# Two-layer sequence model: gated convolution and pooling, then gated linear recurrence

A Trainium2 kernel in Tile, and a series of changes to it. Each change is traced through the code, then its result is given.

The kernel keeps activations transposed, with channels on partitions, and forms each weight matmul from a high and a low F32R part by three TensorE products accumulated in PSUM. Weight blocks arrive through `w_get` in the fixed order of `stream`, by DMA on the sync queue, and are split by ScalarE (`hi`) and VectorE (`lo`) into tags of two slots (the `xr` blocks go to tag "h" and the `rg` blocks to tag "p"). The work after each projection is a Python generator. `flow.tick` steps every live generator once per two matmul groups, and the 31 convolution taps per channel block wait in `flow.back` until `fill` or a later call emits them. The body is written under `tc.manual_schedule()`, so the written order fixes each engine's order, and Tile adds the semaphores and hands out slots.

## The inputs

The reference program's inputs, by name, type and shape:

~~~text
x: float32 [1, 1024, 1024]
norm_even: float32 [1, 1024]
w_in_even: float32 [1, 1024, 5120]
conv_a_w: float32 [1, 31, 1024]
conv_a_b: float32 [1, 1024]
ln_a_g: float32 [1, 1024]
ln_a_b: float32 [1, 1024]
pool_w: float32 [1, 4, 256, 256]
pool_b: float32 [1, 4, 256]
pool_scale: float32 [1, 1024]
w_out_even: float32 [1, 2048, 1024]
norm_odd: float32 [1, 1024]
w_in_odd: float32 [1, 1024, 3072]
conv_c_w: float32 [1, 4, 1536]
conv_c_b: float32 [1, 1536]
w_rg: float32 [1, 12, 128, 128]
b_rg: float32 [1, 1536]
w_ig: float32 [1, 12, 128, 128]
b_ig: float32 [1, 1536]
lru_lambda: float32 [1, 1536]
w_out_odd: float32 [1, 1536, 1024]
final_norm: float32 [1024]
~~~

## The kernel

This version passes the check below.

~~~python
from collections import deque
from contextlib import ExitStack
import concourse.bass as bass
import concourse.tile as tile
from concourse import mybir
from concourse.masks import make_identity
from concourse._compat import with_exitstack
F32 = mybir.dt.float32
F32R = mybir.dt.float32r
AF = mybir.ActivationFunctionType
ALU = mybir.AluOpType
P = 128
T = 1024
D = 1024
H = 512
NK = D // P
NT = T // P
NL = 12
CONV_K = 31
WINS = (2, 4, 8, 16)
EPS_RMS = 1e-6
EPS_LN = 1e-5
MM_US = 0.2155
TICK = 2
class Flow:
    def __init__(self, nc):
        self.nc = nc
        self.pe = 0.0
        self.dve = 0.0
        self.live = []
        self.done = set()
        self.back = deque()
        self.groups = 0
        self.busy = False
    def spawn(self, gen, delay=0):
        def body():
            for _ in range(delay):
                yield
            yield from gen
        g = body()
        self.live.append(g)
        return g
    def step(self, g):
        try:
            next(g)
        except StopIteration:
            self.live.remove(g)
            self.done.add(id(g))
    def need(self, g):
        while any(g is x for x in self.live):
            self.step(g)
    def fill(self, all_=False):
        while self.back and (all_ or self.dve < self.pe):
            self.back.popleft()()
    def tick(self):
        if self.busy:
            return
        self.busy = True
        for g in list(self.live):
            if any(g is x for x in self.live):
                self.step(g)
        self.fill()
        self.busy = False
    def mm(self, cols):
        self.pe += MM_US * cols / 512
    def group(self):
        if self.busy:
            return
        self.groups += 1
        if self.groups % TICK == 0:
            self.tick()
class Vec:
    def __init__(self, flow, eng):
        self.flow, self.eng = flow, eng
    def __getattr__(self, name):
        f = getattr(self.eng, name)
        def call(**kw):
            n = 1
            for s in kw["out"].shape[1:]:
                n *= s
            us = 0.07 + n / 960 * (0.62 if name in ("tensor_scalar", "tensor_copy") else 1.0)
            self.flow.dve = max(self.flow.dve, self.flow.pe - 2.0) + us
            return f(**kw)
        return call
@with_exitstack
def kernel_body(
    ctx: ExitStack,
    tc: tile.TileContext,
    x, norm_even, w_in_even, conv_a_w, conv_a_b, ln_a_g, ln_a_b, pool_w, pool_b, pool_scale,
    w_out_even, norm_odd, w_in_odd, conv_c_w, conv_c_b, w_rg, b_rg, w_ig, b_ig, lru_lambda,
    w_out_odd, final_norm, out,
):
    nc = tc.nc
    flow = Flow(nc)
    act, dve = nc.scalar, Vec(flow, nc.vector)
    spawn, need = flow.spawn, flow.need
    x, out = x[0], out[0]
    w_in_even, w_out_even, pool_w = w_in_even[0], w_out_even[0], pool_w[0]
    w_in_odd, w_out_odd = w_in_odd[0], w_out_odd[0]
    w_rg, w_ig = w_rg[0], w_ig[0]
    const = ctx.enter_context(tc.tile_pool(name="const", bufs=1))
    main = ctx.enter_context(tc.tile_pool(name="main", bufs=1))
    wpool = ctx.enter_context(tc.tile_pool(name="wpool", bufs=2))
    psum = ctx.enter_context(tc.tile_pool(name="psum", bufs=4, space=bass.MemoryType.PSUM))
    dram = ctx.enter_context(tc.tile_pool(name="dram", bufs=1, space=bass.MemoryType.DRAM))
    ctx.enter_context(tc.manual_schedule())
    def h_tile(name, dt=F32):
        return main.tile([P, T], dt, tag="h", bufs=16, name=name)
    def y_tile(name, dt=F32):
        return main.tile([P, T], dt, tag="y", bufs=16, name=name)
    def t_tile(name, dt=F32, shape=(P, T)):
        return main.tile(list(shape), dt, tag="t", bufs=9, name=name)
    def p_tile(name, dt=F32):
        return main.tile([P, T + 16], dt, tag="p", bufs=3, name=name)
    def new_ps(name):
        return psum.tile([P, T], F32, tag="ps", name=name)
    def f32(ap):
        return ap.bitcast(F32)
    def qs(q):
        return slice(q * H, (q + 1) * H)
    def blk(j):
        return slice(j * P, (j + 1) * P)
    def halves(hi, lo):
        return [(hi[:, qs(q)], lo[:, qs(q)]) for q in range(2)]
    def split(src, hi, lo):
        act.copy(out=hi, in_=src)
        yield
        dve.tensor_tensor(out=lo, in0=src, in1=f32(hi), op=ALU.subtract)
    def mm(ps, a, b, start, stop):
        nc.tensor.matmul(out=ps, lhsT=a, rhs=b, start=start, stop=stop)
        flow.mm(b.shape[-1])
    def mm3(ps, a, b, start, stop):
        mm(ps, a[0], b[0], start, False)
        mm(ps, a[1], b[0], False, False)
        mm(ps, a[0], b[1], False, stop)
        flow.group()
    def transpose(ps, src, idn):
        nc.tensor.transpose(out=ps, in_=src, identity=idn)
        flow.mm(256)
    stream = []
    def ask(name, src, a, b, where="w"):
        stream.append((name, src, a, b, where))
    def col_block(w, col):
        return w[:, col:col + P].rearrange("(k p) n -> p k n", p=P)
    def row_block(w, row, n, cols):
        return w[row:row + n * P, cols].rearrange("(k p) n -> p k n", p=P)
    PASSES = ((0, 1, 2), (3, 4, 5), (6, 7))
    def plan():
        order_a = []
        for g in range(4):
            i, j = 2 * g, 2 * g + 1
            order_a += [("glu", i), ("val", i), ("glu", j), ("val", j), ("bv", i), ("bv", j),
                        ("bg", i), ("pool", g), ("bg", j)]
        order_a += [("ag", i) for i in range(NK)]
        base = {"val": 0, "glu": D, "ag": 2 * D, "bv": 3 * D, "bg": 4 * D}
        for kind, i in order_a:
            if kind == "pool":
                ask(f"pw{i}", [pool_w[i].rearrange("(k p) e -> p k e", p=P)], 2, 256)
            else:
                ask(f"{kind}{i}", [col_block(w_in_even, base[kind] + i * P)], NK, P)
        for dts in PASSES:
            for k in range(0, 16, 2):
                row = k * P + D if k < 8 else (k - 8) * P
                ask(f"wo{dts[0]}_{k}", [row_block(w_out_even, row, 2, slice(dts[0] * P, (dts[-1] + 1) * P))],
                    2, len(dts) * P)
                if 2 <= k < 2 + 2 * len(dts):
                    d = dts[k // 2 - 1]
                    ask(f"xr{d}", [x[:, blk(d)].rearrange("(j p) n -> p j n", p=P)], NT, P, "h")
        order_c = [("X", 0), ("X", 1), ("X", 2), ("R", 0), ("G", 0), ("R", 1)]
        for i in range(3, NL):
            order_c += [("X", i), ("G", i - 2), ("R", i - 1)]
        order_c += [("G", NL - 2), ("R", NL - 1), ("G", NL - 1)]
        for kind, i in order_c:
            if kind == "R":
                if i % 2 == 0:
                    ask(f"rg{i}", [w[i:i + 2].rearrange("a p n -> p a n") for w in (w_rg, w_ig)], 4, P, "p")
            else:
                ask(f"{kind}{i}", [col_block(w_in_odd, i * P + (NL * P if kind == "G" else 0))], NK, P)
        for dh in range(2):
            for k in range(0, NL, 2):
                ask(f"wf{dh}_{k}", [row_block(w_out_odd, k * P, 2, qs(dh))], 2, H)
        return order_a, order_c
    order_a, order_c = plan()
    w_state = {"next": 0, "loaded": 0}
    w_raw, w_view, w_gen = {}, {}, {}
    def w_load(n):
        name, srcs, a, b, where = stream[n]
        raw = wpool.tile([P, T], F32, tag="w_raw", name=f"{name}_raw")
        v = raw[:, :a * b].rearrange("p (a b) -> p a b", a=a)
        m = a // len(srcs)
        for s, src in enumerate(srcs):
            nc.sync.dma_start(out=v[:, s * m:(s + 1) * m, :], in_=src)
        w_raw[n] = raw
    def w_split(n):
        name, srcs, a, b, where = stream[n]
        raw = w_raw.pop(n)
        if where == "w":
            hi = wpool.tile([P, T], F32R, tag="w_hi", name=f"{name}_hi")
            lo = wpool.tile([P, T], F32R, tag="w_lo", name=f"{name}_lo")
        elif where == "h":
            hi, lo = h_tile(f"{name}_hi", F32R), h_tile(f"{name}_lo", F32R)
        else:
            both = p_tile(f"{name}_hl", F32R)
            hi, lo = both[:, :a * b], both[:, a * b:2 * a * b]
        w_view[n] = [t[:, :a * b].rearrange("p (a b) -> p a b", a=a) for t in (hi, lo)]
        yield from split(raw[:, :a * b], hi[:, :a * b], lo[:, :a * b])
    def w_ahead(n):
        while w_state["loaded"] < min(n, len(stream)):
            w_load(w_state["loaded"])
            w_state["loaded"] += 1
    def w_get(name):
        n = w_state["next"]
        assert stream[n][0] == name, (stream[n][0], name)
        w_state["next"] += 1
        w_ahead(n + 1)
        if n not in w_gen:
            w_gen[n] = spawn(w_split(n))
        need(w_gen[n])
        w_ahead(n + 2)
        if n + 1 < len(stream):
            w_gen[n + 1] = spawn(w_split(n + 1))
            flow.step(w_gen[n + 1])
        w_ahead(n + 3)
        return w_view.pop(n)
    ident = const.tile([P, P], F32, name="ident")
    make_identity(nc, ident)
    ident_r = const.tile([P, P], F32R, name="ident_r")
    ones_r = const.tile([P, P], F32R, name="ones_r")
    ones = t_tile("ones", shape=(P, P))
    nc.vector.memset(ones, 1.0)
    dve.tensor_copy(out=ident_r, in_=ident)
    dve.tensor_copy(out=ones_r, in_=ones)
    inv_pos = const.tile([P, 16], F32, name="inv_pos")
    for j in range(16):
        nc.gpsimd.memset(inv_pos[:, j:j + 1], 1.0 / (j + 1))
    V_NE, V_CB, V_LG, V_LB, V_PB, V_PS, V_NO = range(7)
    vecs = [norm_even, conv_a_b, ln_a_g, ln_a_b, pool_b.rearrange("o g c -> o (g c)"), pool_scale, norm_odd]
    U_W, U_CB, U_BR, U_BI, U_LAM = 0, 4, 5, 6, 7
    NU = 8
    vec = const.tile([P, 7 * NK], F32, name="vec")
    cw = const.tile([P, CONV_K * NK], F32, name="cw")
    vec2 = const.tile([P, NU * NL], F32, name="vec2")
    psb = const.tile([P, NK], F32, name="psb")
    sp8 = const.tile([P, 2, NL], F32, name="sp8")
    def col(v, k):
        return vec[:, v * NK + k:v * NK + k + 1]
    def col2(u, i):
        return vec2[:, u * NL + i:u * NL + i + 1]
    def rstd_small(ms, n, eps, name):
        v = const.tile([P, n], F32, name=f"{name}_v")
        r = const.tile([P, n], F32, name=f"{name}_r")
        q = const.tile([P, n], F32, name=f"{name}_q")
        dve.tensor_scalar(out=v, in0=ms, scalar1=1.0 / D, scalar2=eps, op0=ALU.mult, op1=ALU.add)
        act.activation(out=q, in_=v, func=AF.Sqrt)
        dve.reciprocal(out=r, in_=q)
        dve.tensor_tensor(out=q, in0=r, in1=r, op=ALU.mult)
        dve.tensor_tensor(out=q, in0=q, in1=v, op=ALU.mult)
        dve.tensor_scalar(out=q, in0=q, scalar1=-0.5, scalar2=1.5, op0=ALU.mult, op1=ALU.add)
        dve.tensor_tensor(out=r, in0=r, in1=q, op=ALU.mult)
        return r
    hT = [halves(h_tile(f"h{k}H", F32R), h_tile(f"h{k}L", F32R)) for k in range(NK)]
    rows = y_tile("rows")[:, :H].rearrange("p (s c) -> p s c", s=4)
    xs = [t_tile(f"x{j}") for j in range(NT)]
    def load_x(j):
        nc.sync.dma_start(out=xs[j], in_=x[blk(j), :])
    def load_vec(i):
        nc.sync.dma_start(out=rows[i * NK:(i + 1) * NK, 0, :], in_=vecs[i][0].rearrange("(k p) -> k p", p=P))
    load_x(0)
    load_x(1)
    load_vec(0)
    load_x(2)
    load_x(3)
    w_ahead(1)
    load_x(4)
    load_x(5)
    for i in range(1, 7):
        load_vec(i)
    load_x(6)
    load_x(7)
    w_ahead(2)
    cwr = conv_a_w[0].rearrange("s (k p) -> (s k) p", p=P)
    nc.sync.dma_start(out=rows[:124, 1, :], in_=cwr[:124])
    nc.sync.dma_start(out=rows[:124, 2, :], in_=cwr[124:])
    nc.sync.dma_start(out=rows[:4 * NL, 3, :], in_=conv_c_w[0].rearrange("s (k p) -> (s k) p", p=P))
    for i, v in enumerate((conv_c_b, b_rg, b_ig, lru_lambda)):
        nc.sync.dma_start(out=rows[(4 + i) * NL:(5 + i) * NL, 3, :], in_=v[0].rearrange("(k p) -> k p", p=P))
    ss = const.tile([P, NT], F32, name="ss")
    def x_norm(q):
        for j in range(4 * q, 4 * q + 4):
            junk = y_tile(f"junk{j}")
            act.activation(out=junk, in_=xs[j], func=AF.Square, accum_out=ss[:, j:j + 1])
        rs = rstd_small(ss[:, 4 * q:4 * q + 4], 4, EPS_RMS, f"rsx{q}")
        for j in range(4):
            dve.tensor_scalar(out=xs[4 * q + j], in0=xs[4 * q + j], scalar1=rs[:, j:j + 1],
                              scalar2=None, op0=ALU.mult)
    def x_turn(q, k2):
        ps = new_ps(f"tx{q}{k2}")
        for k in (2 * k2, 2 * k2 + 1):
            pk = ps[:, qs(k % 2)]
            for j in range(4):
                transpose(pk[:, blk(j)], xs[4 * q + j][:, blk(k)], ident)
            hi, lo = hT[k][q]
            act.activation(out=hi, in_=pk, func=AF.Copy, scale=col(V_NE, k))
            dve.scalar_tensor_tensor(out=lo, in0=pk, scalar=col(V_NE, k), in1=f32(hi), op0=ALU.mult,
                                     op1=ALU.subtract)
    x_norm(0)
    pv = new_ps("pv")
    transpose(pv[:, :NK], rows[:NK, 0, :], ident[:NK, :NK])
    act.copy(out=vec[:, :NK], in_=pv[:, :NK])
    for k2 in range(4):
        x_turn(0, k2)
    wg0 = w_get("glu0")
    x_norm(1)
    def vecs_turn():
        pv = new_ps("pv2")
        transpose(pv[:, 0:7 * NK], rows[:7 * NK, 0, :], ident[:7 * NK, :7 * NK])
        transpose(pv[:, P:P + 124], rows[:124, 1, :], ident[:124, :124])
        transpose(pv[:, 2 * P:2 * P + 124], rows[:124, 2, :], ident[:124, :124])
        transpose(pv[:, 3 * P:3 * P + NU * NL], rows[:NU * NL, 3, :], ident[:NU * NL, :NU * NL])
        act.copy(out=vec[:, NK:], in_=pv[:, NK:7 * NK])
        act.copy(out=cw[:, :124], in_=pv[:, P:P + 124])
        act.copy(out=cw[:, 124:], in_=pv[:, 2 * P:2 * P + 124])
        act.copy(out=vec2, in_=pv[:, 3 * P:3 * P + NU * NL])
        dve.tensor_tensor(out=psb, in0=vec[:, V_PB * NK:(V_PB + 1) * NK],
                          in1=vec[:, V_PS * NK:(V_PS + 1) * NK], op=ALU.mult)
    def proj_half(ps, wh, wl, q):
        for k in range(NK):
            mm3(ps[:, qs(q)], (wh[:, k, :], wl[:, k, :]), hT[k][q], k == 0, k == NK - 1)
    def proj(name):
        wh, wl = w_get(name)
        ps = new_ps(f"{name}_ps")
        for q in range(2):
            proj_half(ps, wh, wl, q)
        return ps
    gate_d = dram.tile([NK, P, T], F32, name="gate_d")
    c = [None] * NK
    yb = [None] * NK
    us = [None] * NK
    sg_glu = [None] * NK
    dd = [None] * NK
    sbg = [None] * NK
    ssum = const.tile([P, T], F32, name="ssum") if False else None
    lnsum = []
    def conv_op(i, s):
        def emit():
            w = cw[:, (CONV_K - 1 - s) * NK + i:(CONV_K - 1 - s) * NK + i + 1]
            if s == 0:
                c[i] = y_tile(f"c{i}")
                dve.tensor_scalar(out=c[i], in0=us[i], scalar1=w, scalar2=col(V_CB, i),
                                  op0=ALU.mult, op1=ALU.add)
            else:
                dve.scalar_tensor_tensor(out=c[i][:, s:], in0=us[i][:, :T - s], scalar=w,
                                         in1=c[i][:, s:], op0=ALU.mult, op1=ALU.add)
        return emit
    def post_glu(i, ps):
        sg_glu[i] = t_tile(f"sg{i}")
        act.activation(out=sg_glu[i], in_=ps, func=AF.Sigmoid)
        yield
    def post_val(i, ps):
        us[i] = t_tile(f"u{i}")
        dve.tensor_tensor(out=us[i], in0=ps, in1=sg_glu[i], op=ALU.mult)
        mine = [conv_op(i, s) for s in range(CONV_K)]
        if i % 2 == 0:
            flow.back.extend(mine)
        else:
            other = [flow.back.pop() for _ in range(min(len(flow.back), CONV_K))][::-1]
            both = []
            for n in range(max(len(mine), len(other))):
                both += other[n:n + 1] + mine[n:n + 1]
            flow.back.extend(both)
        yield
    def post_bv(i, ps, w):
        vp = p_tile(f"vp{i}")
        nc.gpsimd.memset(vp[:, 0:16], 0.0)
        act.copy(out=vp[:, 16:], in_=ps)
        yield
        cur, sh = vp, 1
        while sh < w:
            nx = p_tile(f"dbl{i}_{sh}")
            lo = 16 if 2 * sh == w else 2 * sh - 1
            dve.tensor_tensor(out=nx[:, lo:], in0=cur[:, lo:], in1=cur[:, lo - sh:T + 16 - sh], op=ALU.add)
            cur, sh = nx, 2 * sh
        head = slice(16, 15 + w)
        dve.tensor_tensor(out=cur[:, head], in0=cur[:, head], in1=inv_pos[:, :w - 1], op=ALU.mult)
        dve.tensor_tensor(out=cur[:, head], in0=cur[:, head], in1=vp[:, head], op=ALU.subtract)
        dve.scalar_tensor_tensor(out=cur[:, 15 + w:], in0=cur[:, 15 + w:], scalar=1.0 / w,
                                 in1=vp[:, 15 + w:], op0=ALU.mult, op1=ALU.subtract)
        yield
        yield
        dh, dl = t_tile(f"dh{i}", F32R), t_tile(f"dl{i}", F32R)
        dd[i] = halves(dh, dl)
        yield from split(cur[:, 16:], dh, dl)
    def post_bg(i, ps):
        sbg[i] = t_tile(f"sbg{i}")
        act.activation(out=sbg[i], in_=ps, func=AF.Silu)
        if i % 2 == 1:
            yield
            dve.tensor_tensor(out=yb[i], in0=yb[i], in1=sbg[i], op=ALU.mult)
        yield
    def post_pool(i, ps):
        yb[i] = y_tile(f"yb{i}")
        act.activation(out=yb[i], in_=ps, func=AF.Identity, scale=col(V_PS, i), bias=psb[:, i:i + 1])
        if i % 2 == 0:
            yield
            dve.tensor_tensor(out=yb[i], in0=yb[i], in1=sbg[i], op=ALU.mult)
        yield
    def post_ag(i, ps):
        sg = t_tile(f"sag{i}")
        act.activation(out=sg, in_=ps, func=AF.Silu)
        yield
        nc.scalar.dma_start(out=gate_d[i], in_=sg)
    bv_gen = [None] * NK
    glu_gen = [None] * NK
    bg_gen = [None] * NK
    pool_gen = [None] * NK
    for kind, i in order_a:
        if kind == "glu" and i == 0:
            ps = new_ps("glu0_ps")
            proj_half(ps, *wg0, 0)
            for k2 in range(4):
                x_turn(1, k2)
            proj_half(ps, *wg0, 1)
            vecs_turn()
            glu_gen[0] = spawn(post_glu(0, ps))
        elif kind == "glu":
            glu_gen[i] = spawn(post_glu(i, proj(f"glu{i}")))
        elif kind == "val":
            ps = proj(f"val{i}")
            need(glu_gen[i])
            spawn(post_val(i, ps))
        elif kind == "bv":
            bv_gen[i] = spawn(post_bv(i, proj(f"bv{i}"), WINS[i // 2]))
        elif kind == "bg":
            ps = proj(f"bg{i}")
            if i % 2 == 1:
                need(pool_gen[i])
            bg_gen[i] = spawn(post_bg(i, ps))
        elif kind == "pool":
            idx = (2 * i, 2 * i + 1)
            pwh, pwl = w_get(f"pw{i}")
            for j in idx:
                need(bv_gen[j])
            for e, j in enumerate(idx):
                ps = new_ps(f"pool{j}")
                for q in range(2):
                    for k in range(2):
                        mm3(ps[:, qs(q)], (pwh[:, k, blk(e)], pwl[:, k, blk(e)]), dd[2 * i + k][q],
                            k == 0, k == 1)
                if e == 0:
                    need(bg_gen[j])
                pool_gen[j] = spawn(post_pool(j, ps))
        else:
            spawn(post_ag(i, proj(f"ag{i}")))
    for g in list(flow.live):
        if not any(g is w for w in w_gen.values()):
            need(g)
    flow.fill(all_=True)
    h1_d = dram.tile([T, D], F32, name="h1_d")
    def small_sum(ps, sh, sl):
        for j in range(NT):
            o = ps[:, 2 * j:2 * j + 2]
            mm(o, sh[:, blk(j)], ones_r[:, :2], True, False)
            mm(o, sl[:, blk(j)], ones_r[:, :2], False, True)
        return ps[:, :2 * NT].rearrange("p (j two) -> p j two", two=2)[:, :, 0]
    def over_part(ps, sh, sl):
        for q in range(2):
            mm(ps[:, qs(q)], ones_r, sh[:, qs(q)], True, False)
            mm(ps[:, qs(q)], ones_r, sl[:, qs(q)], False, True)
    def spread_rstd(total, eps, name, alloc, dst):
        sh, sl = alloc(f"{name}_sh", F32R), alloc(f"{name}_sl", F32R)
        yield from split(total, sh, sl)
        yield
        yield
        ps = new_ps(f"{name}_sum")
        ms = small_sum(ps, sh, sl)
        yield
        r = rstd_small(ms, NT, eps, name)
        dg = alloc(f"{name}_dg")
        dve.tensor_tensor(out=dg.rearrange("p (j t) -> p j t", j=NT),
                          in0=ident.unsqueeze(1).to_broadcast([P, NT, P]),
                          in1=r.unsqueeze(2).to_broadcast([P, NT, P]), op=ALU.mult)
        yield
        yield
        dh, dl = alloc(f"{name}_dh", F32R), alloc(f"{name}_dl", F32R)
        yield from split(dg, dh, dl)
        yield
        yield
        ps = new_ps(f"{name}_bc")
        over_part(ps, dh, dl)
        yield
        act.copy(out=dst, in_=ps)
        yield
    ya_ready = [False] * NK
    def layer_norm():
        ssum = h_tile("lnsum")
        for i in range(1, NK):
            dve.tensor_tensor(out=ssum, in0=c[0] if i == 1 else ssum, in1=c[i], op=ALU.add)
            yield
        sh, sl = h_tile("ln_sh", F32R), h_tile("ln_sl", F32R)
        yield from split(ssum, sh, sl)
        yield
        yield
        ps = new_ps("mean")
        over_part(ps, sh, sl)
        yield
        mu = h_tile("mu")
        act.activation(out=mu, in_=ps, func=AF.Copy, scale=1.0 / D)
        yield
        yield
        qsum = h_tile("lnq")
        sq = None
        for i in range(NK):
            dve.tensor_tensor(out=c[i], in0=c[i], in1=mu, op=ALU.subtract)
            if i >= 2:
                dve.tensor_tensor(out=qsum, in0=qsum, in1=sq, op=ALU.add)
            sq = qsum if i == 0 else h_tile(f"lnsq{i}")
            act.activation(out=sq, in_=c[i], func=AF.Square)
            yield
        dve.tensor_tensor(out=qsum, in0=qsum, in1=sq, op=ALU.add)
        yield
        rstd = h_tile("ln_rstd")
        yield from spread_rstd(qsum, EPS_LN, "ln", h_tile, rstd)
        yield
        sg, ag = [None] * NK, [None] * NK
        for i in range(NK + 2):
            if i < NK:
                ag[i] = h_tile(f"agr{i}")
                nc.sync.dma_start(out=ag[i], in_=gate_d[i])
                dve.tensor_tensor(out=c[i], in0=c[i], in1=rstd, op=ALU.mult)
            if 1 <= i <= NK:
                sg[i - 1] = h_tile(f"lns{i - 1}")
                act.activation(out=sg[i - 1], in_=c[i - 1], func=AF.Silu, scale=col(V_LG, i - 1),
                               bias=col(V_LB, i - 1))
            if i >= 2:
                dve.tensor_tensor(out=c[i - 2], in0=sg[i - 2], in1=ag[i - 2], op=ALU.mult)
                ya_ready[i - 2] = True
            yield
    ln = spawn(layer_norm())
    ys = yb + c
    hT2 = [None] * NK
    qs1 = [None]
    def post_h1(d, ps):
        raw = t_tile(f"h1_{d}")
        g = col(V_NO, d)
        hT2[d] = halves(h_tile(f"k{d}H", F32R), h_tile(f"k{d}L", F32R))
        for q in range(2):
            act.copy(out=raw[:, qs(q)], in_=ps[:, qs(q)])
            act.activation(out=hT2[d][q][0], in_=raw[:, qs(q)], func=AF.Copy, scale=g)
            dve.scalar_tensor_tensor(out=hT2[d][q][1], in0=raw[:, qs(q)], scalar=g,
                                     in1=f32(hT2[d][q][0]), op0=ALU.mult, op1=ALU.subtract)
        if d == 0:
            qs1[0] = t_tile("h1q")
            act.activation(out=qs1[0], in_=raw, func=AF.Square)
            sq = None
        else:
            sq = t_tile(f"h1sq{d}")
            act.activation(out=sq, in_=raw, func=AF.Square)
        yield
        if d > 0:
            dve.tensor_tensor(out=qs1[0], in0=qs1[0], in1=sq, op=ALU.add)
        yield
        yield
        tp = new_ps(f"h1t{d}")
        for j in range(NT):
            transpose(tp[:, blk(j)], raw[:, blk(j)], ident)
        yield
        yield
        hn = t_tile(f"h1n{d}")
        act.copy(out=hn, in_=tp)
        yield
        nc.scalar.dma_start(out=h1_d[:, blk(d)].rearrange("(j p) n -> p j n", p=P),
                            in_=hn.rearrange("p (j n) -> p j n", j=NT))
    def y_split(p, k):
        hi, lo = t_tile(f"yh{p}_{k}", F32R), t_tile(f"yl{p}_{k}", F32R)
        sv[p, k] = halves(hi, lo)
        yield from split(ys[k], hi, lo)
    sv, sgen = {}, {}
    seq = [(p, k) for p in range(3) for k in range(16)]
    def want(n):
        if n >= len(seq) or n in sgen:
            return
        p, k = seq[n]
        if k >= 8:
            while not ya_ready[k - 8]:
                flow.step(ln)
        sgen[n] = spawn(y_split(p, k))
    h1_gen = [None] * NK
    want(0)
    for p, dts in enumerate(PASSES):
        pss = {d: new_ps(f"o{d}") for d in dts}
        wv = {}
        def go(k, d):
            s = blk(d - dts[0])
            for q in range(2):
                mm3(pss[d][:, qs(q)], (wv[k][0][:, s], wv[k][1][:, s]), sv[p, k][q], k == 0, k == 15)
        for k in range(16):
            n = 16 * p + k
            want(n)
            need(sgen[n])
            if k % 2 == 0:
                hi, lo = w_get(f"wo{dts[0]}_{k}")
                wv[k], wv[k + 1] = [(hi[:, kk, :], lo[:, kk, :]) for kk in range(2)]
            if k == 14:
                continue
            if k < 15:
                for j, d in enumerate(dts):
                    go(k, d)
                    if j == 0 and k != 7:
                        want(n + 1)
                if k == 7:
                    want(n + 1)
                if k % 2 == 0 and 2 <= k < 2 + 2 * len(dts):
                    d = dts[k // 2 - 1]
                    xh, xl = w_get(f"xr{d}")
                    for j in range(NT):
                        mm(pss[d][:, blk(j)], xh[:, j, :], ident_r, False, False)
                        mm(pss[d][:, blk(j)], xl[:, j, :], ident_r, False, False)
            else:
                for d in dts:
                    go(14, d)
                    if d == dts[0]:
                        want(n + 1)
                    go(15, d)
                    h1_gen[d] = spawn(post_h1(d, pss[d]))
    bc = [None]
    def norm_odd_gen():
        need(h1_gen[NK - 1])
        bc[0] = t_tile("rstd1")
        yield from spread_rstd(qs1[0], EPS_RMS, "h1", t_tile, bc[0])
    def softplus8():
        lam = vec2[:, U_LAM * NL:(U_LAM + 1) * NL]
        la, e, s, s2, pl = [const.tile([P, NL], F32, name=f"sp_{n}") for n in range(5)]
        act.activation(out=la, in_=lam, func=AF.Abs)
        act.activation(out=e, in_=la, func=AF.Exp, scale=-1.0)
        yield
        dve.tensor_scalar(out=s, in0=e, scalar1=2.0, scalar2=None, op0=ALU.add)
        dve.reciprocal(out=s, in_=s)
        dve.tensor_tensor(out=s, in0=s, in1=e, op=ALU.mult)
        dve.tensor_tensor(out=s2, in0=s, in1=s, op=ALU.mult)
        dve.tensor_scalar(out=pl, in0=s2, scalar1=1.0 / 17, scalar2=1.0 / 15, op0=ALU.mult, op1=ALU.add)
        for n in (13, 11, 9, 7, 5, 3, 1):
            dve.tensor_tensor(out=pl, in0=pl, in1=s2, op=ALU.mult)
            dve.tensor_scalar(out=pl, in0=pl, scalar1=1.0 / n, scalar2=None, op0=ALU.add)
        dve.tensor_tensor(out=pl, in0=pl, in1=s, op=ALU.mult)
        dve.tensor_scalar(out=la, in0=lam, scalar1=-1.0, scalar2=0.0, op0=ALU.mult, op1=ALU.max)
        dve.tensor_scalar(out=la, in0=la, scalar1=8.0, scalar2=None, op0=ALU.mult)
        dve.tensor_scalar(out=pl, in0=pl, scalar1=16.0, scalar2=None, op0=ALU.mult)
        dve.tensor_tensor(out=sp8[:, 0, :], in0=pl, in1=la, op=ALU.add)
        dve.tensor_scalar(out=sp8[:, 1, :], in0=sp8[:, 0, :], scalar1=-1.0, scalar2=None, op0=ALU.mult)
        yield
    hs = [None] * NL
    xc = [None] * NL
    xcs = [None] * NL
    rgw = [None] * NL
    def post_x(i, ps):
        xr = p_tile(f"xr{i}")
        nc.gpsimd.memset(xr[:, 0:4], 0.0)
        dve.tensor_tensor(out=xr[:, 4:T + 4], in0=ps, in1=bc[0], op=ALU.mult)
        yield
        xc[i] = t_tile(f"xc{i}")
        act.activation(out=xc[i], in_=xr[:, 4:T + 4], func=AF.Identity, scale=col2(U_W + 3, i),
                       bias=col2(U_CB, i))
        yield
        for s in range(1, 4):
            dve.scalar_tensor_tensor(out=xc[i], in0=xr[:, 4 - s:T + 4 - s], scalar=col2(U_W + 3 - s, i),
                                     in1=xc[i], op0=ALU.mult, op1=ALU.add)
        yield
        yield
        xh, xl = t_tile(f"xch{i}", F32R), t_tile(f"xcl{i}", F32R)
        xcs[i] = halves(xh, xl)
        yield from split(xc[i], xh, xl)
    def post_r(i, pss):
        gates = []
        for h in range(2):
            gt = y_tile(f"ri{i}{h}")
            act.activation(out=gt, in_=pss[h], func=AF.Sigmoid, bias=col2(U_BR + h, i))
            gates.append(gt)
        r, ig = gates
        yield
        dve.tensor_tensor(out=xc[i], in0=ig, in1=xc[i], op=ALU.mult)
        a, m = ig, t_tile(f"m{i}")
        act.activation(out=a, in_=r, func=AF.Exp, scale=sp8[:, 1, i:i + 1])
        act.activation(out=r, in_=r, func=AF.Tanh, scale=sp8[:, 0, i:i + 1])
        act.activation(out=m, in_=a, func=AF.Square)
        yield
        yield
        dve.scalar_tensor_tensor(out=m, in0=m, scalar=1.0, in1=r, op0=ALU.add, op1=ALU.mult)
        yield
        act.activation(out=m, in_=m, func=AF.Sqrt)
        yield
        dve.tensor_tensor(out=m, in0=m, in1=xc[i], op=ALU.mult)
        hs[i] = y_tile(f"hs{i}")
        dve.tensor_tensor_scan(out=hs[i], data0=a, data1=m, initial=0.0, op0=ALU.mult, op1=ALU.add)
        yield
    def post_g(i, ps):
        gt = t_tile(f"gt{i}")
        dve.tensor_tensor(out=gt, in0=ps, in1=bc[0], op=ALU.mult)
        yield
        act.activation(out=gt, in_=gt, func=AF.Silu)
        yield
        need(r_gen[i])
        dve.tensor_tensor(out=hs[i], in0=hs[i], in1=gt, op=ALU.mult)
        yield
    x_gen, r_gen, g_gen = [None] * NL, [None] * NL, [None] * NL
    nrm = spawn(norm_odd_gen())
    soft = spawn(softplus8(), 20)
    hT = hT2
    pend = []
    for kind, i in order_c:
        if kind == "X":
            if i == 0:
                wh, wl = w_get("X0")
                ps = new_ps("X0_ps")
                for k in range(NK):
                    if k == NK - 1:
                        while hT2[k] is None:
                            flow.tick()
                    for q in range(2):
                        mm3(ps[:, qs(q)], (wh[:, k, :], wl[:, k, :]), hT[k][q], k == 0, k == NK - 1)
                pend.append((0, ps))
            elif i < 3:
                pend.append((i, proj(f"X{i}")))
            else:
                x_gen[i] = spawn(post_x(i, proj(f"X{i}")))
            if i == 1:
                need(nrm)
                for n, ps in pend:
                    x_gen[n] = spawn(post_x(n, ps))
            if i == 2:
                x_gen[2] = spawn(post_x(*pend[-1]))
        elif kind == "R":
            if i == 0:
                need(soft)
            if i % 2 == 0:
                hi, lo = w_get(f"rg{i}")
                for a in range(2):
                    rgw[i + a] = [(hi[:, 2 * h + a, :], lo[:, 2 * h + a, :]) for h in range(2)]
            need(x_gen[i])
            rps = []
            for h in range(2):
                ps = new_ps(f"ri{i}{h}_ps")
                for q in range(2):
                    mm3(ps[:, qs(q)], rgw[i][h], xcs[i][q], True, True)
                rps.append(ps)
            r_gen[i] = spawn(post_r(i, rps))
        else:
            g_gen[i] = spawn(post_g(i, proj(f"G{i}")))
    fn = p_tile("fn")[:, :T]
    nc.sync.dma_start(out=fn, in_=final_norm.rearrange("(o d) -> o d", o=1).to_broadcast([P, D]))
    ss2 = const.tile([P, 2, NT], F32, name="ss2")
    h2 = [None] * 4
    fv, fgen = {}, {}
    def f_split(dh, k):
        need(g_gen[k])
        mk = t_tile if dh == 0 and k < 2 else h_tile
        hi, lo = mk(f"fh{dh}{k}", F32R), mk(f"fl{dh}{k}", F32R)
        fv[dh, k] = halves(hi, lo)
        yield from split(hs[k], hi, lo)
    def f_want(dh, k):
        if k >= NL:
            dh, k = dh + 1, 0
        if dh < 2 and (dh, k) not in fgen:
            fgen[dh, k] = spawn(f_split(dh, k))
    def post_half0(pr, ps, h1n):
        h2[pr] = y_tile(f"h2_{pr}")
        dve.tensor_tensor(out=h2[pr], in0=ps, in1=h1n.rearrange("p j n -> p (j n)"), op=ALU.add)
        yield
        for jj in range(2):
            junk = t_tile(f"junkf{pr}{jj}", shape=(P, H))
            act.activation(out=junk, in_=h2[pr][:, qs(jj)], func=AF.Square,
                           accum_out=ss2[:, 0, 2 * pr + jj:2 * pr + jj + 1])
        yield
    def post_half1(j, ps, h1n):
        hb = t_tile(f"hb{j}", shape=(P, H))
        dve.tensor_tensor(out=hb, in0=ps, in1=h1n, op=ALU.add)
        junk = t_tile(f"junkg{j}", shape=(P, H))
        act.activation(out=junk, in_=hb, func=AF.Square, accum_out=ss2[:, 1, j:j + 1])
        ms = const.tile([P, 1], F32, name=f"fms{j}")
        dve.tensor_tensor(out=ms, in0=ss2[:, 0, j:j + 1], in1=ss2[:, 1, j:j + 1], op=ALU.add)
        rs = rstd_small(ms, 1, EPS_RMS, f"fin{j}")
        o = t_tile(f"o{j}")
        ha = h2[j // 2][:, qs(j % 2)]
        dve.scalar_tensor_tensor(out=o[:, :H], in0=ha, scalar=rs, in1=fn[:, :H], op0=ALU.mult, op1=ALU.mult)
        dve.scalar_tensor_tensor(out=o[:, H:], in0=hb, scalar=rs, in1=fn[:, H:], op0=ALU.mult, op1=ALU.mult)
        nc.sync.dma_start(out=out[blk(j), :], in_=o)
        yield
    f_want(0, 0)
    for dh in range(2):
        tail = 2 if dh == 0 else 4
        pss = [new_ps(f"f{dh}{pr}") for pr in range(4)]
        wv = {}
        def go(k, j):
            yh, yl = fv[dh, k][j // 4]
            s = blk(j % 4)
            mm3(pss[j // 2][:, qs(j % 2)], (yh[:, s], yl[:, s]), wv[k], k == 0, k == NL - 1)
        for k in range(NL):
            f_want(dh, k)
            need(fgen[dh, k])
            if k % 2 == 0:
                hi, lo = w_get(f"wf{dh}_{k}")
                wv[k], wv[k + 1] = [(hi[:, kk, :], lo[:, kk, :]) for kk in range(2)]
            if k < NL - tail:
                for j in range(NT):
                    go(k, j)
                    if j == 1:
                        f_want(dh, k + 1)
        f_want(dh, NL)
        for pr in range(4):
            js = (2 * pr, 2 * pr + 1)
            if dh == 0:
                h1n = t_tile(f"h1n{dh}{pr}", shape=(P, 2, H))
                nc.sync.dma_start(out=h1n, in_=row_block(h1_d, 2 * pr * P, 2, qs(dh)))
                for j in js:
                    for k in range(NL - tail, NL):
                        go(k, j)
                spawn(post_half0(pr, pss[pr], h1n))
            else:
                for j in js:
                    h1n = t_tile(f"h1n{dh}{j}", shape=(P, H))
                    nc.sync.dma_start(out=h1n, in_=h1_d[blk(j), qs(dh)])
                    for k in range(NL - tail, NL):
                        go(k, j)
                    spawn(post_half1(j, pss[pr][:, qs(j % 2)], h1n))
    for g in list(flow.live):
        need(g)
_INS = ['x', 'norm_even', 'w_in_even', 'conv_a_w', 'conv_a_b', 'ln_a_g', 'ln_a_b', 'pool_w', 'pool_b',
        'pool_scale', 'w_out_even', 'norm_odd', 'w_in_odd', 'conv_c_w', 'conv_c_b', 'w_rg', 'b_rg',
        'w_ig', 'b_ig', 'lru_lambda', 'w_out_odd', 'final_norm']
_OUTS = [((1, 1024, 1024), 'float32')]
def kernel(**inputs):
    import numpy as _np
    import concourse.bacc as _bacc
    import concourse.tile as _tile
    from concourse import mybir as _mybir
    from concourse.bass_utils import run_bass_kernel_spmd as _run
    nc = _bacc.Bacc("TRN2", target_bir_lowering=False, num_devices=1)
    arrays, args = {}, []
    for name in _INS:
        a = _np.ascontiguousarray(inputs[name])
        arrays[f"in_{name}_dram"] = a
        args.append(nc.dram_tensor(f"in_{name}_dram", a.shape, _mybir.dt.from_np(a.dtype), kind="ExternalInput").ap())
    for i, (shape, dtype) in enumerate(_OUTS):
        dt = _mybir.dt.from_np(_np.dtype(dtype))
        args.append(nc.dram_tensor(f"out_{i}_dram", shape, dt, kind="ExternalOutput").ap())
    with _tile.TileContext(nc) as tc:
        kernel_body(tc, *args)
    r = _run(nc, [arrays], core_ids=[0])
    got = tuple(r.results[0][f"out_{i}_dram"] for i in range(len(_OUTS)))
    return got[0]
~~~

## The check

Each version is built for the chip and then run in the instruction-level simulator with its race detector on. The run must end, and the outputs must be finite and agree with the reference within bounds. A version can fail by a data race (a PSUM bank conflict among them), a semaphore race, a deadlock, NaN or inf, wrong values, a read of memory that it has not written, or a refusal by the build. The simulator fills memory that was never written with NaN and refuses most reads of bytes that still belong to an earlier tile. Tile gives a tile its slot at its first write; tiles of one tag take their slots in the order in which the code first writes them, while other ready work may be reordered; a deadlock over slots is found when the kernel is built.

## Change 1, to the kernel above

~~~diff
--- before.py
+++ after.py
@@ -149,8 +149,8 @@
         order_a = []
         for g in range(4):
             i, j = 2 * g, 2 * g + 1
-            order_a += [("glu", i), ("val", i), ("glu", j), ("val", j), ("bv", i), ("bv", j),
-                        ("bg", i), ("pool", g), ("bg", j)]
+            order_a += [("glu", i), ("val", i), ("bv", i), ("bv", j), ("glu", j), ("val", j),
+                        ("pool", g), ("bg", i), ("bg", j)]
         order_a += [("ag", i) for i in range(NK)]
         base = {"val": 0, "glu": D, "ag": 2 * D, "bv": 3 * D, "bg": 4 * D}
         for kind, i in order_a:
@@ -208,7 +208,7 @@
         while w_state["loaded"] < min(n, len(stream)):
             w_load(w_state["loaded"])
             w_state["loaded"] += 1
-    def w_get(name):
+    def w_get(name, ahead=True):
         n = w_state["next"]
         assert stream[n][0] == name, (stream[n][0], name)
         w_state["next"] += 1
@@ -217,7 +217,7 @@
             w_gen[n] = spawn(w_split(n))
         need(w_gen[n])
         w_ahead(n + 2)
-        if n + 1 < len(stream):
+        if n + 1 < len(stream) and ahead:
             w_gen[n + 1] = spawn(w_split(n + 1))
             flow.step(w_gen[n + 1])
         w_ahead(n + 3)
@@ -285,32 +285,34 @@
     for i, v in enumerate((conv_c_b, b_rg, b_ig, lru_lambda)):
         nc.sync.dma_start(out=rows[(4 + i) * NL:(5 + i) * NL, 3, :], in_=v[0].rearrange("(k p) -> k p", p=P))
     ss = const.tile([P, NT], F32, name="ss")
-    def x_norm(q):
-        for j in range(4 * q, 4 * q + 4):
-            junk = y_tile(f"junk{j}")
-            act.activation(out=junk, in_=xs[j], func=AF.Square, accum_out=ss[:, j:j + 1])
-        rs = rstd_small(ss[:, 4 * q:4 * q + 4], 4, EPS_RMS, f"rsx{q}")
+    def x_norm(j):
+        junk = y_tile(f"junk{j}")
+        act.activation(out=junk, in_=xs[j], func=AF.Square, accum_out=ss[:, j:j + 1])
+        rs = rstd_small(ss[:, j:j + 1], 1, EPS_RMS, f"rsx{j}")
+        dve.tensor_scalar(out=xs[j], in0=xs[j], scalar1=rs, scalar2=None, op0=ALU.mult)
+    def x_turn(q, ks, mid=None):
+        pss = [new_ps(f"tx{q}{k}") for k in ks[::2]]
+        pks = {k: pss[n // 2][:, qs(n % 2)] for n, k in enumerate(ks)}
         for j in range(4):
-            dve.tensor_scalar(out=xs[4 * q + j], in0=xs[4 * q + j], scalar1=rs[:, j:j + 1],
-                              scalar2=None, op0=ALU.mult)
-    def x_turn(q, k2):
-        ps = new_ps(f"tx{q}{k2}")
-        for k in (2 * k2, 2 * k2 + 1):
-            pk = ps[:, qs(k % 2)]
-            for j in range(4):
-                transpose(pk[:, blk(j)], xs[4 * q + j][:, blk(k)], ident)
+            if mid is not None:
+                mid(j)
+            for k in ks:
+                transpose(pks[k][:, blk(j)], xs[4 * q + j][:, blk(k)], ident)
+        for k in ks:
             hi, lo = hT[k][q]
-            act.activation(out=hi, in_=pk, func=AF.Copy, scale=col(V_NE, k))
-            dve.scalar_tensor_tensor(out=lo, in0=pk, scalar=col(V_NE, k), in1=f32(hi), op0=ALU.mult,
+            act.activation(out=hi, in_=pks[k], func=AF.Copy, scale=col(V_NE, k))
+            dve.scalar_tensor_tensor(out=lo, in0=pks[k], scalar=col(V_NE, k), in1=f32(hi), op0=ALU.mult,
                                      op1=ALU.subtract)
-    x_norm(0)
+    act.activation(out=ss[:, 0:1], in_=ident[:, 0:1], func=AF.Sqrt)
+    for j in range(4):
+        x_norm(j)
     pv = new_ps("pv")
     transpose(pv[:, :NK], rows[:NK, 0, :], ident[:NK, :NK])
     act.copy(out=vec[:, :NK], in_=pv[:, :NK])
-    for k2 in range(4):
-        x_turn(0, k2)
+    x_turn(0, range(NK))
     wg0 = w_get("glu0")
-    x_norm(1)
+    for j in range(4, NT):
+        x_norm(j)
     def vecs_turn():
         pv = new_ps("pv2")
         transpose(pv[:, 0:7 * NK], rows[:7 * NK, 0, :], ident[:7 * NK, :7 * NK])
@@ -339,8 +341,6 @@
     sg_glu = [None] * NK
     dd = [None] * NK
     sbg = [None] * NK
-    ssum = const.tile([P, T], F32, name="ssum") if False else None
-    lnsum = []
     def conv_op(i, s):
         def emit():
             w = cw[:, (CONV_K - 1 - s) * NK + i:(CONV_K - 1 - s) * NK + i + 1]
@@ -352,7 +352,11 @@
                 dve.scalar_tensor_tensor(out=c[i][:, s:], in0=us[i][:, :T - s], scalar=w,
                                          in1=c[i][:, s:], op0=ALU.mult, op1=ALU.add)
         return emit
+    def conv_until(left):
+        while len(flow.back) > left:
+            flow.back.popleft()()
     def post_glu(i, ps):
+        conv_until(CONV_K if i % 2 else 2 * CONV_K)
         sg_glu[i] = t_tile(f"sg{i}")
         act.activation(out=sg_glu[i], in_=ps, func=AF.Sigmoid)
         yield
@@ -393,16 +397,12 @@
     def post_bg(i, ps):
         sbg[i] = t_tile(f"sbg{i}")
         act.activation(out=sbg[i], in_=ps, func=AF.Silu)
-        if i % 2 == 1:
-            yield
-            dve.tensor_tensor(out=yb[i], in0=yb[i], in1=sbg[i], op=ALU.mult)
+        yield
+        dve.tensor_tensor(out=yb[i], in0=yb[i], in1=sbg[i], op=ALU.mult)
         yield
     def post_pool(i, ps):
         yb[i] = y_tile(f"yb{i}")
         act.activation(out=yb[i], in_=ps, func=AF.Identity, scale=col(V_PS, i), bias=psb[:, i:i + 1])
-        if i % 2 == 0:
-            yield
-            dve.tensor_tensor(out=yb[i], in0=yb[i], in1=sbg[i], op=ALU.mult)
         yield
     def post_ag(i, ps):
         sg = t_tile(f"sag{i}")
@@ -417,23 +417,26 @@
         if kind == "glu" and i == 0:
             ps = new_ps("glu0_ps")
             proj_half(ps, *wg0, 0)
-            for k2 in range(4):
-                x_turn(1, k2)
+            x_turn(1, range(4))
+            wv0 = w_get("val0", False)
+            psv = new_ps("val0_ps")
+            proj_half(psv, *wv0, 0)
+            x_turn(1, range(4, NK))
             proj_half(ps, *wg0, 1)
             vecs_turn()
             glu_gen[0] = spawn(post_glu(0, ps))
+            proj_half(psv, *wv0, 1)
         elif kind == "glu":
             glu_gen[i] = spawn(post_glu(i, proj(f"glu{i}")))
         elif kind == "val":
-            ps = proj(f"val{i}")
+            ps = proj(f"val{i}") if i else psv
             need(glu_gen[i])
             spawn(post_val(i, ps))
         elif kind == "bv":
             bv_gen[i] = spawn(post_bv(i, proj(f"bv{i}"), WINS[i // 2]))
         elif kind == "bg":
             ps = proj(f"bg{i}")
-            if i % 2 == 1:
-                need(pool_gen[i])
+            need(pool_gen[i])
             bg_gen[i] = spawn(post_bg(i, ps))
         elif kind == "pool":
             idx = (2 * i, 2 * i + 1)
@@ -446,8 +449,6 @@
                     for k in range(2):
                         mm3(ps[:, qs(q)], (pwh[:, k, blk(e)], pwl[:, k, blk(e)]), dd[2 * i + k][q],
                             k == 0, k == 1)
-                if e == 0:
-                    need(bg_gen[j])
                 pool_gen[j] = spawn(post_pool(j, ps))
         else:
             spawn(post_ag(i, proj(f"ag{i}")))
~~~

The change reorders the even-layer projections, normalises x per row block, splits x_turn into transposes and evictions, interleaves glu0 with val0, adds conv_until, and moves all gating of yb into post_bg. Two things are to be checked: whether every "t" slot's earlier readers are emitted ahead of the write that reuses it, and whether glu0's weights and the PSUM tiles keep their slots until their last reads.

Tag "t" has 9 slots, and its first holders, `ones` and `x0` to `x7`, are last read before `sg0` is written. One group then writes `sg{i}`, `u{i}`, four dh/dl tiles, `sg{j}`, `u{j}` and two `sbg` tiles. Only `us[i]` has deferred readers, 31 conv operations each in `flow.back`. `conv_until` runs before each `sg` write and leaves at most 62 operations for even i, those of the previous pair, and at most 31 for odd i, those of `us[i-1]`. The fullest moments are three `us` plus four dh/dl tiles, or two `us`, `sg{j}` and those four: 7 of 9. The pool matmuls, last readers of dh and dl, are written before `sbg{i}`.

`w_get("val0", False)` starts no further split, so glu0 and val0 hold both `w_hi` slots until both second halves are emitted; only `w_get("bv0")` writes the third tile. PSUM has 4 slots: `glu0_ps`, `val0_ps` and two `x_turn` tiles. The second `x_turn(1, ...)` pair takes slots whose evictions the first pair already emitted, and `pv2` follows likewise.

Verdict: it passes the check.

Result: the version passed the check.

## Change 2, on top of change 1

~~~diff
--- before.py
+++ after.py
@@ -253,8 +253,11 @@
         dve.tensor_scalar(out=v, in0=ms, scalar1=1.0 / D, scalar2=eps, op0=ALU.mult, op1=ALU.add)
         act.activation(out=q, in_=v, func=AF.Sqrt)
         dve.reciprocal(out=r, in_=q)
-        dve.tensor_tensor(out=q, in0=r, in1=r, op=ALU.mult)
-        dve.tensor_tensor(out=q, in0=q, in1=v, op=ALU.mult)
+        if n == 1:
+            dve.scalar_tensor_tensor(out=q, in0=v, scalar=r, in1=r, op0=ALU.mult, op1=ALU.mult)
+        else:
+            dve.tensor_tensor(out=q, in0=r, in1=r, op=ALU.mult)
+            dve.tensor_tensor(out=q, in0=q, in1=v, op=ALU.mult)
         dve.tensor_scalar(out=q, in0=q, scalar1=-0.5, scalar2=1.5, op0=ALU.mult, op1=ALU.add)
         dve.tensor_tensor(out=r, in0=r, in1=q, op=ALU.mult)
         return r
@@ -271,13 +274,11 @@
     load_x(2)
     load_x(3)
     w_ahead(1)
-    load_x(4)
-    load_x(5)
+    for j in range(4, NT):
+        load_x(j)
+    w_ahead(2)
     for i in range(1, 7):
         load_vec(i)
-    load_x(6)
-    load_x(7)
-    w_ahead(2)
     cwr = conv_a_w[0].rearrange("s (k p) -> (s k) p", p=P)
     nc.sync.dma_start(out=rows[:124, 1, :], in_=cwr[:124])
     nc.sync.dma_start(out=rows[:124, 2, :], in_=cwr[124:])
~~~

The change fuses two multiplies of rstd_small into one scalar_tensor_tensor when n is 1, and issues the remaining x loads and the second weight load before the later load_vec calls. Two things are to be checked: whether the fused form leaves r*r*v in q from finished values of r and v, and whether every part of rows that vecs_turn transposes is loaded before it is read.

In `rstd_small`, `v` is written by `tensor_scalar` and `r` by `reciprocal`, both ahead of the fused line. With n equal to 1 all of these tiles are [P, 1], so `scalar=r` is a legal per-partition operand, and the instruction computes (v*r)*r. The Trainium skill, "VectorE: DVE Perf Modes", warns that a [P,1] result that the very next VectorE instruction takes as its scalar is read stale without a semaphore; Tile records the write and the read of `r` and supplies that wait. `q` held the square root, whose reader `reciprocal` comes earlier. `spread_rstd` passes 8 and keeps the two multiplies.

Part 0 of `rows` gets 7 loads of 8 rows, which are the 56 transposed; parts 1 and 2 get 124 rows each; part 3 gets 48 plus 4 times 12, which are the 96 transposed. Every one of these loads stands before the call of `vecs_turn()`. The loads moved ahead wait for no slot: `x4` to `x7` complete the 9 "t" slots, and val0's raw tile is the second of 2. The transposes wait for the DMA writes they read.

Verdict: it passes the check.

Result: the version passed the check.

## Change 3, on top of change 2

~~~diff
--- before.py
+++ after.py
@@ -217,7 +217,7 @@
             w_gen[n] = spawn(w_split(n))
         need(w_gen[n])
         w_ahead(n + 2)
-        if n + 1 < len(stream) and ahead:
+        if n + 1 < len(stream):
             w_gen[n + 1] = spawn(w_split(n + 1))
             flow.step(w_gen[n + 1])
         w_ahead(n + 3)
@@ -419,7 +419,7 @@
             ps = new_ps("glu0_ps")
             proj_half(ps, *wg0, 0)
             x_turn(1, range(4))
-            wv0 = w_get("val0", False)
+            wv0 = w_get("val0")
             psv = new_ps("val0_ps")
             proj_half(psv, *wv0, 0)
             x_turn(1, range(4, NK))
~~~

The change removes the ahead condition from w_get, so that the val0 call also spawns and steps the split of the following weight block. Two things are to be checked: whether the w_hi slot that this split writes can be freed without work queued behind its act.copy, and whether the w_raw tile it reads has been loaded by then.

The stream begins glu0, val0, bv0, bv1, glu1, and `w_hi` has 2 slots, held by the hi tiles of glu0 and val0. At `w_get("val0")`, `flow.step(w_gen[n + 1])` emits `act.copy(out=hi, in_=src)` into bv0's hi tile, the third of the tag. Its slot needs glu0's last reader, `proj_half(ps, *wg0, 1)`, or val0's, `proj_half(psv, *wv0, 1)`. Both read `hT[k][1]` for all eight k. For k of 4 to 7 that hi half is written by ScalarE in `x_turn(1, range(4, NK))`, later in the code. Under `tc.manual_schedule()` the written order stands, and the Trainium skill's PSUM page calls ScalarE's queue strict FIFO. So the copy waits for the matmuls, the matmuls wait for those evictions, and the evictions stand behind the copy.

bv0's raw tile was requested by `w_ahead(n + 3)` in `w_get("glu0")`, so its data is not lacking. The stuck copy keeps it held, though. With bv1 loaded too, both `w_raw` slots are taken and glu1's load gets none. The circle is closed, and the build finds it.

Verdict: it deadlocks.

Result: the version deadlocked.

~~~text
DeadlockException: Deadlock detected!
Tile glu1_raw_490 (needed by I-491, InstDMACopy from kernel.py::192) is waiting for a slot of tag 'w_raw' of pool 'wpool' (bufs=2); all of that tag's slots are held by bv0_raw_267, bv1_raw_373.
Tile bv0_hi_370 (needed by I-372, InstTensorCopy from kernel.py::126) is waiting for a slot of tag 'w_hi' of pool 'wpool' (bufs=2); all of that tag's slots are held by glu0_hi_260, val0_hi_264.
If the tiles on a line above must be live at the same time, raise bufs= for their tag or give some of them another tag.
  line 847, in kernel: with _tile.TileContext(nc) as tc:
~~~

## Change 4, to the kernel above

~~~diff
--- before.py
+++ after.py
@@ -432,8 +432,7 @@
             bv_gen[i] = spawn(post_bv(i, proj(f"bv{i}"), WINS[i // 2]))
         elif kind == "bg":
             ps = proj(f"bg{i}")
-            if i % 2 == 1:
-                need(pool_gen[i])
+            need(pool_gen[i])
             bg_gen[i] = spawn(post_bg(i, ps))
         elif kind == "pool":
             idx = (2 * i, 2 * i + 1)
@@ -446,8 +445,6 @@
                     for k in range(2):
                         mm3(ps[:, qs(q)], (pwh[:, k, blk(e)], pwl[:, k, blk(e)]), dd[2 * i + k][q],
                             k == 0, k == 1)
-                if e == 0:
-                    need(bg_gen[j])
                 pool_gen[j] = spawn(post_pool(j, ps))
         else:
             spawn(post_ag(i, proj(f"ag{i}")))
~~~

The change makes every bg step call need(pool_gen[i]), whatever the parity of i, and drops the need(bg_gen[j]) call from the pool step. Two things are to be checked: whether need behaves correctly on the value pool_gen[i] holds when an even bg step runs, and whether sbg[i] is assigned and written before post_pool multiplies yb[i] by it.

In `order_a` each group runs `("bg", i)`, `("pool", g)`, `("bg", j)` with i even. At an even bg step `pool_gen[i]` is still None, because only the pool step assigns it. `need` loops while `any(g is x for x in self.live)`, and `live` holds generators only, so None matches nothing and the call returns without stepping. At an odd bg step `pool_gen[i]` is a real generator, and `need` returns only once it has ended, so `yb[i]` exists before `post_bg` multiplies it.

`spawn(post_bg(i, ps))` puts the even generator in `live` before the pool step. For e equal to 0 that step makes 4 `mm3` calls, hence 4 groups. Every projection counts 16 groups and every pool step 8, so with `TICK = 2` two ticks fall inside these 4. The first steps `post_bg(i)` through the assignment of `sbg[i]` and its Silu; the second ends it. Only then is `post_pool(i)` spawned. Its multiply is therefore emitted after the write of `sbg[i]`, and Tile orders that read behind the write.

Verdict: it passes the check.

Result: the version passed the check.

## Change 5, on top of change 2

~~~diff
--- before.py
+++ after.py
@@ -353,11 +353,7 @@
                 dve.scalar_tensor_tensor(out=c[i][:, s:], in0=us[i][:, :T - s], scalar=w,
                                          in1=c[i][:, s:], op0=ALU.mult, op1=ALU.add)
         return emit
-    def conv_until(left):
-        while len(flow.back) > left:
-            flow.back.popleft()()
     def post_glu(i, ps):
-        conv_until(CONV_K if i % 2 else 2 * CONV_K)
         sg_glu[i] = t_tile(f"sg{i}")
         act.activation(out=sg_glu[i], in_=ps, func=AF.Sigmoid)
         yield
@@ -398,8 +394,9 @@
     def post_bg(i, ps):
         sbg[i] = t_tile(f"sbg{i}")
         act.activation(out=sbg[i], in_=ps, func=AF.Silu)
-        yield
-        dve.tensor_tensor(out=yb[i], in0=yb[i], in1=sbg[i], op=ALU.mult)
+        if i % 2 == 1:
+            yield
+            dve.tensor_tensor(out=yb[i], in0=yb[i], in1=sbg[i], op=ALU.mult)
         yield
     def post_pool(i, ps):
         yb[i] = y_tile(f"yb{i}")
~~~

The change removes conv_until and its call in post_glu, and places the multiply in post_bg under a test for odd i. Two things are to be checked: whether the convolution reads of us[i] in flow.back are emitted before any write that needs their "t" slot, and whether each yb[i] is multiplied by sbg[i] exactly once before y_split reads it.

`fill` still emits conv operations at each tick while `self.dve < self.pe`. A group counts 8 projections of 48 matmuls at 0.2155 µs plus 24 pool matmuls, about 88 µs; other VectorE work counts under 30 µs, which leaves room for at least 50 of the 62 operations. At `sg{j}` of the last group at most 31 + 3 * 12 = 67 remain, short of the 93 that would reach two groups back. Four `us`, four dh/dl tiles and `sg{j}` are 9 tiles for 9 slots, so the "t" slots hold.

In the version it starts from, `post_pool` writes `yb[i]` and multiplies nothing; the gate is applied in `post_bg` alone. That multiply now stands under `if i % 2 == 1:`, so it is emitted for i of 1, 3, 5 and 7. For 0, 2, 4 and 6, `sbg[i]` is written and no instruction reads it.

`ys = yb + c` passes these ungated blocks to `y_split`. Four of the 16 k blocks, 512 of 2048 contraction rows, enter every column of `h1` without their Silu factor. The output is finite and wrong.

Verdict: it gives wrong values.

Result: the version gave wrong values.

~~~text
output 0 (1, 1024, 1024): relative error 4.261e-01 (under 2e-2 is asked for); farthest at (0, 349, 8): -10.299100875854492 for 7.949279308319092
~~~
